# A change to a kernel

A Trainium2 kernel in Tile for eight cores. Each change is traced through the code before it is run; then its result is given, and at the end why.

## The inputs

From the reference program:

~~~python
D_MODEL = 1024
BATCH = 1
SEQ = 1024
DEPTH = 1
CHUNK = 64
N_META = 16
D_MIX = D_MODEL
D_LRU = D_MIX // 2
D_ATT = D_MIX - D_LRU
N_ATT_HEADS = 4
ATT_VDIM = D_ATT // N_ATT_HEADS
ATT_QKDIM = ATT_VDIM // 2
D_QK = N_ATT_HEADS * 2 * ATT_QKDIM
ROT_DIM = ATT_QKDIM // 4
ROPE_THETA = 500000.0
N_LRU_BLOCKS = 8
LRU_BLOCK = D_LRU // N_LRU_BLOCKS
CONV_W = 4
LRU_C = 8.0
Q_BLOCK = 128
EPS = 1e-6
SUBLN_EPS = 1e-5
D_IN = 2 * D_QK + D_ATT + D_ATT + D_LRU + D_LRU
kernel_name = "hybrid_diffattn_rglru_meta_chunk_causal"
_first_inputs = setup_float32
_narrow_inputs = setup_float32
~~~

The reference program's inputs, by name, type and shape, before any split over the cores:

~~~text
x: bfloat16 [1, 1024, 1024]
meta_tokens: bfloat16 [16, 1024]
norm_w: bfloat16 [1, 1024]
w_in: bfloat16 [1, 1024, 3072]
conv_w: bfloat16 [1, 4, 512]
conv_b: bfloat16 [1, 512]
w_rgate: bfloat16 [1, 8, 64, 64]
b_rgate: bfloat16 [1, 512]
w_igate: bfloat16 [1, 8, 64, 64]
b_igate: bfloat16 [1, 512]
lru_L: bfloat16 [1, 512]
lambda_q1: bfloat16 [1, 64]
lambda_k1: bfloat16 [1, 64]
lambda_q2: bfloat16 [1, 64]
lambda_k2: bfloat16 [1, 64]
subln_w: bfloat16 [1, 128]
w_out: bfloat16 [1, 1024, 1024]
final_norm_w: bfloat16 [1024]
~~~

## The kernel

This version passes the check below.

~~~python
import numpy as np
import concourse.bass as bass
import concourse.tile as tile
from concourse import mybir
from concourse.libnrt import PhysicalAddress, get_dma_mask_from_physical, logical_to_physical_core_id
AF = mybir.ActivationFunctionType
OP = mybir.AluOpType
AX = mybir.AxisListType
BF = mybir.dt.bfloat16
F32 = mybir.dt.float32
EIGHT = ("core_a", "core_b", "hbm")
LAM_INIT = 0.2
EPS = 1e-6
SUBLN_EPS = 1e-5
T = 1040
H = 528
BIG = -1.0e30
def input_shard_spec():
    return {
        "x": (None, EIGHT, None),
        "conv_w": (None, None, EIGHT),
        "conv_b": (None, EIGHT),
        "w_rgate": (None, EIGHT, None, None),
        "b_rgate": (None, EIGHT),
        "w_igate": (None, EIGHT, None, None),
        "b_igate": (None, EIGHT),
        "lru_L": (None, EIGHT),
    }
def _bf16(a):
    import ml_dtypes
    return np.ascontiguousarray(np.asarray(a, np.float32).astype(ml_dtypes.bfloat16))
def _consts():
    c = np.zeros((128, 256), np.float32)
    c[:, 0:128] = np.eye(128)
    for b in (0, 64):
        for i in range(8):
            c[b + i + 8, 128 + b + i] = -1.0
            c[b + i, 128 + b + i + 8] = 1.0
    return c
def _mask_rows():
    m = np.zeros((32, T + 1024), np.float32)
    m[0, 0:T] = 1.0
    for j in range(8):
        m[1 + j, 16 + 128 * j + 64:16 + 128 * j + 128] = BIG
        m[1 + j, T + 128 * j:T + 128 * j + 64] = 1.0
    return m
def _rope_rows():
    pos = np.arange(T, dtype=np.float32)
    inv = np.power(np.float32(500000.0), -np.arange(0, 16, 2, dtype=np.float32) / np.float32(16))
    ang = pos[:, None] * inv[None, :].astype(np.float32)
    cos, sin = np.cos(ang).T, np.sin(ang).T
    return np.stack([np.concatenate([cos, cos]), np.concatenate([sin, sin])], axis=1)
def kernel(tc, ins, outs):
    nc = tc.nc
    groups = [list(range(8))]
    pid = nc.partition_id()
    head = pid // 2
    par = pid % 2
    cst = nc.inline_tensor(_bf16(_consts()), name="cst_tab")
    mask_d = nc.inline_tensor(_bf16(_mask_rows()), name="mask_tab")
    rope_d = nc.inline_tensor(_bf16(_rope_rows()), name="rope_tab")
    fac_d = nc.inline_tensor(np.array([[1.0, 0.0], [0.0, 1.0]], np.float32), name="fac_tab")
    x, out = ins["x"], outs[0]
    w_in, w_out = ins["w_in"], ins["w_out"]
    PE, ACT, DVE, POOL = mybir.EngineType.PE, mybir.EngineType.Activation, mybir.EngineType.DVE, mybir.EngineType.Pool
    with tc.sbuf_pool(name="sb", bufs=1) as sb, \
         tc.psum_pool(name="ps", bufs=1) as ps, \
         nc.allow_non_contiguous_dma(reason="small vectors"):
        order = tc.manual_schedule(engines={PE, ACT, DVE, POOL})
        order.__enter__()
        def S(shape, dt, name, bufs=None):
            if bufs is None:
                return sb.tile(shape, dt, name=name)
            return sb.tile(shape, dt, name=name, tag=name, bufs=bufs)
        def big(shape=(128, 1024), dt=F32):
            return ps.tile(list(shape), dt, name="big", tag="big", bufs=2)
        def gen(shape, dt=F32):
            return ps.tile(list(shape), dt, name="gen", tag="gen", bufs=4)
        x_nat = S([128, 1024], BF, "x_nat")
        nc.sync.dma_start(out=x_nat[:, 0:256], in_=x[0, :, 0:256])
        nw8 = S([8, 128], BF, "nw8")
        nc.sync.dma_start(out=nw8[:], in_=ins["norm_w"][0, :].rearrange("(k p) -> k p", p=128))
        nc.sync.dma_start(out=x_nat[:, 256:1024], in_=x[0, :, 256:1024])
        cc = S([128, 256], BF, "cc")
        ident, perm = cc[:, 0:128], cc[:, 128:256]
        ones = S([128, 128], BF, "ones")
        nc.gpsimd.memset(ones[:], 1.0)
        nc.gpsimd.affine_select(out=ident, in_=ones[:], pattern=[[1, 128]], compare_op=OP.is_equal, fill=0.0, base=0, channel_multiplier=-1)
        nc.scalar.preload_act_table_set("natural_log_exp_and_others")
        w3 = w_in[0, :, :].rearrange("(k p) c -> p k c", p=128)
        wl = S([128, 8, 128], BF, "wl")
        wqk = S([128, 8, 128], BF, "wqk")
        for ks_ in (slice(0, 4), slice(4, 8)):
            for b, (w, c) in enumerate(((wl, 2048), (wl, 2560), (wqk, 0), (wqk, 512))):
                e = nc.scalar if w is wl and ks_.start == 0 else nc.sync
                e.dma_start(out=w[:, ks_, 64 * (b % 2):64 * (b % 2) + 64], in_=w3[:, ks_, bass.ds(pid * 64 + c, 64)])
        xm = S([16, 1024], BF, "xm")
        nc.gpsimd.dma_start(out=xm[:], in_=ins["meta_tokens"][:, :])
        nwb = S([16, 1024], BF, "nwb")
        nc.gpsimd.dma_start(out=nwb[:], in_=ins["norm_w"][0:1, :].to_broadcast([16, 1024]))
        sr = S([8, 2, 64], BF, "sr")
        wri = S([128, 128], BF, "wri")
        rt = S([128, 2, T], BF, "rt")
        kqT = S([128, T + 1024], BF, "kqT")
        kT, qT = kqT[:, 0:T], kqT[:, T:T + 1024]
        lq = S([128, 4, 64], BF, "lq")
        fab = S([128, 2], F32, "fab")
        sw = S([128, 128], BF, "sw")
        nc.vector.memset(rt[:, 0, :], 1.0)
        nc.vector.memset(rt[:, 1, :], 0.0)
        eps_t = S([128, 3], F32, "eps_t")
        nc.vector.memset(eps_t[:, 0:1], EPS)
        nc.vector.memset(eps_t[:, 1:2], SUBLN_EPS)
        nc.vector.memset(eps_t[:, 2:3], 1e-36)
        nmz = S([128, 8, 128], BF, "nmz")
        junk = S([128, 1024], BF, "junk")
        junk2 = S([128, 512], BF, "junk2")
        pieces = ((0, 1), (1, 2), (3, 3), (6, 2))
        where = {k0 + j: (n, j) for n, (k0, kn) in enumerate(pieces) for j in range(kn)}
        uT = [S([128, kn, 128], BF, f"uT{i}") for i, (k0, kn) in enumerate(pieces)]
        ev = [S([128, 8, kn, 128], BF, f"ev{i}") for i, (k0, kn) in enumerate(pieces)]
        pn = gen([128, 8], BF)
        nc.tensor.transpose(pn[:], nw8[:], cc[0:8, 0:8])
        nwT = S([128, 8], F32, "nwT")
        nc.vector.tensor_copy(out=nwT[:], in_=pn[:])
        for i, (k0, kn) in enumerate(pieces):
            tp = gen([128, 3, 128], BF)
            for j in range(kn):
                k = k0 + j
                nc.tensor.transpose(tp[:, j, :], x_nat[:, 128 * k:128 * k + 128], ident)
            for j in range(kn):
                k = k0 + j
                if k % 2 == 0:
                    nc.vector.tensor_scalar(out=uT[i][:, j, :], in0=tp[:, j, :], scalar1=nwT[:, k:k + 1], scalar2=None, op0=OP.mult)
                else:
                    nc.scalar.activation(out=uT[i][:, j, :], in_=tp[:, j, :], func=AF.Copy, scale=nwT[:, k:k + 1])
        st = S([128, 4], F32, "st")
        nc.scalar.activation(out=junk[:, 0:512], in_=x_nat[:, 0:512], func=AF.Square, accum_out=st[:, 0:1])
        nc.vector.tensor_tensor_reduce(out=junk2[:], in0=x_nat[:, 512:1024], in1=x_nat[:, 512:1024], scale=1.0, scalar=1024.0 * EPS,
                                       op0=OP.mult, op1=OP.add, accum_out=st[:, 1:2])
        nc.vector.tensor_tensor(out=st[:, 2:3], in0=st[:, 0:1], in1=st[:, 1:2], op=OP.add)
        nc.scalar.activation(out=st[:, 3:4], in_=st[:, 2:3], func=AF.Ln, scale=1.0 / 1024)
        nc.scalar.activation(out=st[:, 3:4], in_=st[:, 3:4], func=AF.Exp, scale=-0.5)
        rs = st[:, 3:4]
        rh = S([128, 2], BF, "rh")
        nc.vector.tensor_copy(out=rh[:, 0:1], in_=rs)
        nc.vector.tensor_tensor(out=rh[:, 1:2], in0=rs, in1=rh[:, 0:1], op=OP.subtract)
        rs5 = S([128, 1], F32, "rs5")
        nc.vector.tensor_scalar(out=rs5[:], in0=rs, scalar1=0.5, scalar2=None, op0=OP.mult)
        wu = big()
        for j in range(3):
            nc.tensor.matmul(wu[:, 0:512], x_nat[:, 0:128], x_nat[:, 0:512], start=True, stop=True)
        rr = S([2, 128], BF, "rr")
        ra_rs = S([2, 8, 128], BF, "ra_rs")
        on2 = S([2, 128], BF, "on2")
        nc.vector.memset(on2[:], 1.0)
        NP = len(pieces)
        pl = big()
        pk = big()
        def proj(k):
            n, j = where[k]
            for w, p in ((wl, pl), (wqk, pk)):
                for hf in range(2):
                    nc.tensor.matmul(p[:, 512 * hf:512 * hf + 512], w[:, k, :], ev[n][:, 4 * hf:4 * hf + 4, j, :], start=(k == 0), stop=(k == 7))
        def st_rr():
            ptr = gen([2, 128], BF)
            nc.tensor.transpose(ptr[:], rh[:], ident)
            nc.vector.tensor_copy(out=rr[:], in_=ptr[:])
        with tc.collective(replica_groups=groups, shared_outs=[e[:] for e in ev] + [ra_rs[:]], sems=NP + 1) as cl:
            for i in range(NP):
                inc = cl.remote_dma_broadcast_einops(ev[i][:], uT[i][:], remote_sem=cl.sems[i], repeat="R p k t -> S p R k t")
            nc.gpsimd.dma_start(out=sr[0:4, :, :], in_=ins["conv_w"][0, :, :].unsqueeze(1).to_broadcast([4, 2, 64]))
            for i, n in enumerate(("conv_b", "b_rgate", "b_igate", "lru_L")):
                nc.gpsimd.dma_start(out=sr[4 + i:5 + i, :, :], in_=ins[n][0:1, :].unsqueeze(1).to_broadcast([1, 2, 64]))
            for i in range(NP):
                cl.wait_inc(cl.sems[i], inc, acquire=[ev[i][:]])
                if i == 0:
                    proj(0)
                    st_rr()
                    incr = cl.remote_dma_broadcast_einops(ra_rs[:], rr[:], remote_sem=cl.sems[NP], repeat="R p t -> S p R t")
            cl.wait_inc(cl.sems[NP], incr, acquire=[ra_rs[:]])
        nc.sync.dma_start(out=perm, in_=cst[:, 128:256])
        nc.sync.dma_start(out=rt[0:16, :, :], in_=rope_d[:, :, :])
        nc.sync.dma_start(out=rt[64:80, :, :], in_=rope_d[:, :, :])
        nc.sync.dma_start(out=kqT[64:96, :], in_=mask_d[:, :])
        for i, n in enumerate(("w_rgate", "w_igate")):
            nc.sync.dma_start(out=wri[:, 64 * i:64 * i + 64], in_=ins[n][0, :, :, :].to_broadcast([2, 64, 64]))
        nc.vector.memset(kqT[96:128, :], 0.0)
        nc.gpsimd.memset(nmz[:], 0.0)
        wg = S([128, 8, 512], BF, "wg")
        wvh = S([128, 8, 128], BF, "wvh")
        wo = S([128, 8, 1024], BF, "wo")
        fw = S([128, 1024], BF, "fw")
        def st_meta():
            tpm = gen([128, 8, 16], BF)
            for k in range(8):
                nc.tensor.transpose(tpm[:, k, :], um[:, 128 * k:128 * k + 128], cc[0:16, 0:16])
            umT = S([128, 8, 16], BF, "umT")
            nc.vector.tensor_copy(out=umT[:], in_=tpm[:])
            return umT
        sm0 = S([16, 2], F32, "sm0")
        nc.scalar.activation(out=junk[0:16, :], in_=xm[:], func=AF.Square, accum_out=sm0[:, 0:1])
        nc.scalar.activation(out=sm0[:, 1:2], in_=sm0[:, 0:1], func=AF.Ln, scale=1.0 / 1024, bias=eps_t[0:16, 0:1])
        nc.scalar.activation(out=sm0[:, 1:2], in_=sm0[:, 1:2], func=AF.Exp, scale=-0.5)
        um = S([16, 1024], BF, "um")
        nc.vector.scalar_tensor_tensor(out=um[:], in0=xm[:], scalar=sm0[:, 1:2], in1=nwb[:], op0=OP.mult, op1=OP.mult)
        wv = S([128, 8, 512], BF, "wv")
        nc.scalar.dma_start(out=wv[:], in_=w3[:, :, 1024:1536])
        for i, n in enumerate(("lambda_q1", "lambda_k1", "lambda_q2", "lambda_k2")):
            nc.sync.dma_start(out=lq[:, i, :], in_=ins[n][0:1, :].to_broadcast([128, 64]))
        nc.sync.dma_start(out=fab[:], in_=fac_d[bass.ds(par, 1), :].to_broadcast([128, 2]))
        nc.sync.dma_start(out=sw[:], in_=ins["subln_w"][0:1, :].to_broadcast([128, 128]))
        for k in range(1, 4):
            proj(k)
        umT = st_meta()
        proj(4)
        proj(5)
        rx = [gen([128, 512]) for hf in range(2)]
        for hf in range(2):
            nc.tensor.matmul(rx[hf][:], on2[:], ra_rs[:, 4 * hf:4 * hf + 4, :], start=True, stop=True)
        rxs = S([128, 1024], F32, "rxs")
        for hf in range(2):
            nc.scalar.activation(out=rxs[:, 512 * hf:512 * hf + 512], in_=rx[hf][:], func=AF.Copy)
        proj(6)
        psr = gen([128, 8])
        nc.tensor.matmul(psr[:], sr[:].rearrange("p a c -> p (a c)"), cc[0:8, 0:8], start=True, stop=True)
        svf = S([128, 8], F32, "svf")
        nc.vector.tensor_copy(out=svf[:], in_=psr[:])
        dg = S([64, 4, 64], BF, "dg")
        for j in range(4):
            nc.gpsimd.tensor_scalar(out=dg[:, j, :], in0=cc[0:64, 0:64], scalar1=svf[0:64, j:j + 1], scalar2=None, op0=OP.mult)
        hb = S([128, 2], F32, "hb")
        nc.vector.tensor_scalar(out=hb[:], in0=svf[:, 5:7], scalar1=0.5, scalar2=None, op0=OP.mult)
        L = svf[:, 7:8]
        spt = S([128, 8], F32, "spt")
        nc.vector.tensor_scalar(out=spt[:, 5:6], in0=L, scalar1=-1.0, scalar2=None, op0=OP.mult)
        nc.vector.tensor_tensor(out=spt[:, 0:1], in0=L, in1=spt[:, 5:6], op=OP.min)
        nc.scalar.activation(out=spt[:, 1:2], in_=spt[:, 0:1], func=AF.Exp)
        nc.vector.tensor_scalar(out=spt[:, 2:3], in0=spt[:, 1:2], scalar1=1.0, scalar2=None, op0=OP.add)
        nc.scalar.activation(out=spt[:, 3:4], in_=spt[:, 2:3], func=AF.Ln)
        nc.vector.tensor_scalar(out=spt[:, 4:5], in0=spt[:, 2:3], scalar1=-1.0, scalar2=None, op0=OP.add)
        nc.vector.tensor_tensor(out=spt[:, 4:5], in0=spt[:, 1:2], in1=spt[:, 4:5], op=OP.subtract)
        nc.vector.tensor_tensor(out=spt[:, 3:4], in0=spt[:, 3:4], in1=spt[:, 4:5], op=OP.add)
        nc.vector.tensor_scalar(out=spt[:, 5:6], in0=L, scalar1=-1.0, scalar2=0.0, op0=OP.mult, op1=OP.max)
        nc.vector.tensor_tensor(out=spt[:, 3:4], in0=spt[:, 3:4], in1=spt[:, 5:6], op=OP.add)
        sp4 = S([128, 2], F32, "sp4")
        nc.vector.tensor_scalar(out=sp4[:, 0:1], in0=spt[:, 3:4], scalar1=4.0, scalar2=None, op0=OP.mult)
        nc.vector.tensor_scalar(out=sp4[:, 1:2], in0=spt[:, 3:4], scalar1=-4.0, scalar2=None, op0=OP.mult)
        nc.scalar.preload_act_table_set("exp_and_others")
        proj(7)
        def proj_m(w):
            pt = gen([128, 16])
            for k in range(8):
                nc.tensor.matmul(pt[:], w[:, k, :], umT[:, k, :], start=(k == 0), stop=(k == 7))
            return pt
        lxb = S([128, 3 + T], BF, "lxb")
        nc.gpsimd.memset(lxb[:, 0:3], 0.0)
        pm = proj_m(wl)
        nc.vector.tensor_copy(out=lxb[0:64, 3:19], in_=pm[0:64, :])
        kq0 = S([128, T], BF, "kq0")
        pm = proj_m(wqk)
        nc.vector.tensor_copy(out=kq0[:, 0:16], in_=pm[:])
        def evac(dst, o, src, hf):
            nc.vector.tensor_tensor(out=dst[:, o + 512 * hf:o + 512 * hf + 512], in0=src[:, 512 * hf:512 * hf + 512], in1=rxs[:, 512 * hf:512 * hf + 512], op=OP.mult)
        evac(kq0, 16, pk, 0)
        va = S([128, 8, 130], BF, "va")
        vo = S([128, 4, 2, 130], BF, "vo")
        nc.gpsimd.memset(vo[:, :, :, 128:130], 1.0)
        vm = S([128, 130], BF, "vm")
        nc.gpsimd.memset(vm[:], 0.0)
        nc.gpsimd.memset(vm[0:16, 128:129], 1.0)
        def st_v():
            pv = gen([128, 4, 128])
            for k in range(8):
                n, j = where[k]
                nc.tensor.matmul(pv[:].rearrange("p a b -> p (a b)"), uT[n][:, j, :], wv[:, k, :], start=(k == 0), stop=(k == 7))
            nc.scalar.activation(out=vo[:, :, 0, 0:128], in_=pv[:], func=AF.Copy, scale=rs)
            nc.vector.tensor_scalar(out=vo[:, :, 1, 0:128], in0=pv[:], scalar1=rs, scalar2=None, op0=OP.mult)
        def st_vm():
            pm = gen([16, 128])
            for k in range(8):
                nc.tensor.matmul(pm[:], umT[:, k, :], wvh[:, k, :], start=(k == 0), stop=(k == 7))
            nc.vector.tensor_copy(out=vm[0:16, 0:128], in_=pm[:])
        order.__exit__(None, None, None)
        order = tc.manual_schedule(engines={ACT, POOL})
        order.__enter__()
        kc = S([128, T], BF, "kc")
        ks = S([128, T], BF, "ks")
        prm = gen([128, 16])
        nc.tensor.matmul(prm[:], perm, kq0[:, 0:16], start=True, stop=True)
        nc.vector.tensor_tensor(out=ks[:, 0:16], in0=prm[:], in1=rt[:, 1, 0:16], op=OP.mult)
        def rope(hf):
            lo, hi, xlo = 528 * hf, 528 + 512 * hf, 16 + 512 * hf
            prp = gen([128, 512])
            nc.tensor.matmul(prp[:], perm, kq0[:, xlo:hi], start=True, stop=True)
            nc.vector.tensor_tensor(out=kc[:, lo:hi], in0=kq0[:, lo:hi], in1=rt[:, 0, lo:hi], op=OP.mult)
            nc.vector.tensor_tensor(out=ks[:, xlo:hi], in0=prp[:], in1=rt[:, 1, xlo:hi], op=OP.mult)
            nc.vector.tensor_tensor(out=kT[0:64, lo:hi], in0=kc[64:128, lo:hi], in1=ks[64:128, lo:hi], op=OP.add)
            nc.vector.tensor_tensor(out=qT[0:64, 512 * hf:512 * hf + 512], in0=kc[0:64, xlo:hi], in1=ks[0:64, xlo:hi], op=OP.add)
        evac(lxb, 19, pl, 0)
        rope(0)
        evac(lxb, 19, pl, 1)
        evac(kq0, 16, pk, 1)
        st_v()
        with tc.collective(replica_groups=groups, shared_outs=[va[:]], sems=1) as cl:
            inc = cl.remote_dma_broadcast_einops(va[:], vo[:].rearrange("p a b c -> p (a b) c"), remote_sem=cl.sems[0], rearrange="R p S c -> S p R c")
            cl.wait_inc(cl.sems[0], inc, acquire=[va[:]])
        nc.gpsimd.tensor_copy(out=wvh[0:1, 0, 0:1], in_=vo[0:1, 0, 0, 0:1])
        nc.gpsimd.tensor_copy(out=wg[0:1, 0, 0:1], in_=vo[0:1, 0, 0, 0:1])
        nc.sync.dma_start(out=wvh[:], in_=w3[:, :, bass.ds(head * 128 + 1024, 128)])
        nc.sync.dma_start(out=wg[:], in_=w3[:, :, 1536:2048])
        nc.gpsimd.tensor_copy(out=wo[:, 0, 0:1], in_=vo[:, 0, 0, 0:1])
        nc.gpsimd.tensor_copy(out=wo[:, 4, 0:1], in_=vo[:, 0, 0, 0:1])
        nc.gpsimd.tensor_copy(out=fw[0:1, 0:1], in_=vo[0:1, 0, 0, 0:1])
        wol = w_out[0, 512:1024, :].rearrange("(r s c) f -> r c s f", r=8, s=4)
        for r in range(8):
            nc.sync.dma_start(out=wo[16 * r:16 * r + 16, 4:8, :], in_=wol[r])
        nc.sync.dma_start(out=wo[:, 0:4, :], in_=w_out[0, 0:512, :].rearrange("(h p) f -> p h f", p=128))
        nc.sync.dma_start(out=fw[:], in_=ins["final_norm_w"][:].rearrange("(o f) -> o f", o=1).to_broadcast([128, 1024]))
        sgl = S([128, 1024], BF, "sgl")
        nc.scalar.activation(out=sgl[64:128, :], in_=lxb[64:128, 19:19 + 1024], func=AF.Tanh, scale=0.5)
        W = H // 2
        xc = S([128, 2, W], BF, "xc")
        for c in range(2):
            pc = gen([128, W])
            for b in range(2):
                o = 512 * b + W * c
                for j in range(4):
                    nc.tensor.matmul(pc[64 * b:64 * b + 64, :], dg[:, j, :], lxb[0:64, o + j:o + j + W], start=(j == 0), stop=(j == 3))
            nc.scalar.activation(out=xc[:, c, :], in_=pc[:], func=AF.Identity, bias=svf[:, 4:5])
        rope(1)
        sg2 = S([128, 512], F32, "sg2")
        def st_sg2(b):
            cs = slice(512 * b, 512 * b + 512)
            nc.vector.scalar_tensor_tensor(out=sg2[64 * b:64 * b + 64, :], in0=sgl[64:128, cs], scalar=1.0, in1=lxb[64:128, 19 + 512 * b:531 + 512 * b], op0=OP.add, op1=OP.mult)
        tg = S([128, 512], F32, "tg")
        swf = S([128, 128], F32, "swf")
        G = S([128, 4, 128], F32, "G")
        gate_psum = []
        def st_gate_mm():
            pgt = gen([128, 512])
            gate_psum.append(pgt)
            for k in range(8):
                n, j = where[k]
                nc.tensor.matmul(pgt[:], uT[n][:, j, :], wg[:, k, :], start=(k == 0), stop=(k == 7))
        def st_lam():
            lt = S([128, 64], F32, "lt")
            ls = S([128, 4], F32, "ls")
            for i in range(2):
                nc.vector.tensor_tensor(out=lt[:], in0=lq[:, 2 * i, :], in1=lq[:, 2 * i + 1, :], op=OP.mult)
                nc.vector.tensor_reduce(out=ls[:, i:i + 1], in_=lt[:], axis=AX.X, op=OP.add)
            nc.scalar.activation(out=ls[:, 0:2], in_=ls[:, 0:2], func=AF.Exp)
            nc.vector.tensor_scalar(out=ls[:, 2:3], in0=ls[:, 1:2], scalar1=ls[:, 0:1], scalar2=-LAM_INIT, op0=OP.subtract, op1=OP.add)
            fac = S([128, 1], F32, "fac")
            nc.vector.scalar_tensor_tensor(out=fac[:], in0=ls[:, 2:3], scalar=fab[:, 1:2], in1=fab[:, 0:1], op0=OP.mult, op1=OP.add)
            return fac
        def st_gate_act():
            pgt = gate_psum[0]
            nc.scalar.preload_act_table_set("exp_and_others")
            nc.gpsimd.tensor_scalar(out=swf[:], in0=sw[:], scalar1=0.5 * (1.0 - LAM_INIT), scalar2=rs, op0=OP.mult, op1=OP.mult)
            nc.scalar.activation(out=tg[:], in_=pgt[:], func=AF.Tanh, scale=rs5[:])
            nc.scalar.preload_act_table_set("natural_log_exp_and_others")
        SC = 0.125
        mxm = S([128, 8], F32, "mxm")
        kmT = S([128, 128], BF, "kmT")
        nc.gpsimd.memset(kmT[:], 0.0)
        nc.gpsimd.tensor_copy(out=kmT[:, 0:16], in_=kT[:, 0:16])
        oo = S([128, 8, 128], BF, "oo")
        probs = {}
        def meta_max(hf):
            smm = gen([128, 4, 16])
            for i in range(4):
                q0 = 512 * hf + 128 * i
                nc.tensor.matmul(smm[:, i, :], qT[:, q0:q0 + 128], kT[:, 0:16], start=True, stop=True)
            nc.vector.tensor_reduce(out=mxm[:, 4 * hf:4 * hf + 4], in_=smm[:], axis=AX.X, op=OP.max, negate=True)
        def st_scores(i):
            qs = slice(128 * i, 128 * i + 128)
            nk = 128 * (i + 1)
            p = gen([128, 512]) if i < 4 else big()
            for a in range(0, nk, 512):
                b = min(a + 512, nk)
                nc.tensor.matmul(p[:, a:b], qT[:, qs], kT[:, 16 + a:16 + b], start=True, stop=True)
            mx = S([128, 1], F32, "mx", 3)
            nc.vector.tensor_reduce(out=mx[:], in_=p[:, 0:nk], axis=AX.X, op=OP.max, negate=True)
            nc.vector.tensor_tensor(out=nmz[:, i, 64:65], in0=mx[:], in1=mxm[:, i:i + 1], op=OP.min)
        def st_row(i):
            pr = gen([128, 128])
            nc.tensor.matmul(pr[:], nmz[:, i, :], ident, start=True, stop=True)
            nc.scalar.activation(out=qT[64:65, 128 * i:128 * i + 128], in_=pr[64:65, :], func=AF.Copy)
        def st_probs(i):
            qs = slice(128 * i, 128 * i + 128)
            P = S([128, 9, 128], BF, "P", 3)
            p = gen([128, 4, 128]) if i < 3 else big((128, 8, 128))
            for j in range(i + 1):
                nc.tensor.matmul(p[:, j, :], kT[:, 16 + 128 * j:144 + 128 * j], qT[:, qs], start=True, stop=True)
            if i < 7:
                nc.tensor.matmul(p[:, i + 1, :], kmT[:], qT[:, qs], start=True, stop=True)
                nc.scalar.activation(out=P[:, 0:i + 2, :], in_=p[:, 0:i + 2, :], func=AF.Exp, scale=SC)
            else:
                pe = gen([128, 128])
                nc.tensor.matmul(pe[:], kmT[:], qT[:, qs], start=True, stop=True)
                nc.scalar.activation(out=P[:, 0:8, :], in_=p[:], func=AF.Exp, scale=SC)
                nc.scalar.activation(out=P[:, 8, :], in_=pe[:], func=AF.Exp, scale=SC)
            probs[i] = P
        def st_av(i):
            P = probs[i]
            o = gen([128, 132])
            for j in range(i + 1):
                nc.tensor.matmul(o[:, 0:129], P[:, j, :], va[:, j, 0:129], start=(j == 0), stop=False)
            nc.tensor.matmul(o[:, 0:129], P[:, i + 1, :], vm[:, 0:129], start=False, stop=True)
            rc = S([128, 1], F32, "rc", 2)
            nc.vector.reciprocal(out=rc[:], in_=o[:, 128:129])
            nc.vector.tensor_scalar(out=oo[:, i, :], in0=o[:, 0:128], scalar1=rc[:], scalar2=fac[:], op0=OP.mult, op1=OP.mult)
        th = S([128, H], F32, "th")
        aa = S([128, H], F32, "aa")
        tr = []
        def st_gates():
            for g in range(2):
                t_ = S([128, H], F32, f"tri{g}")
                for c in range(2):
                    pg = gen([128, W])
                    for b in (0, 64):
                        nc.tensor.matmul(pg[b:b + 64, :], wri[b:b + 64, 64 * g:64 * g + 64], xc[b:b + 64, c, :], start=True, stop=True)
                    nc.scalar.activation(out=t_[:, W * c:W * c + W], in_=pg[:], func=AF.Tanh, scale=0.5, bias=hb[:, g:g + 1])
                tr.append(t_)
        ix = S([128, H], F32, "ix")
        a2 = S([128, H], F32, "a2")
        m2 = S([128, H], F32, "m2")
        mu = S([128, H], F32, "mu")
        bb = S([128, H], F32, "bb")
        def st_th():
            nc.scalar.activation(out=th[:], in_=tr[0][:], func=AF.Tanh, scale=sp4[:, 0:1], bias=sp4[:, 0:1])
            nc.scalar.activation(out=aa[:], in_=tr[0][:], func=AF.Exp, scale=sp4[:, 1:2], bias=sp4[:, 1:2])
            nc.gpsimd.tensor_tensor(out=a2[:], in0=aa[:], in1=aa[:], op=OP.mult)
            nc.gpsimd.tensor_scalar(out=a2[:], in0=a2[:], scalar1=1.0, scalar2=None, op0=OP.add)
            nc.gpsimd.tensor_tensor(out=m2[:], in0=a2[:], in1=th[:], op=OP.mult)
            nc.gpsimd.memset(m2[0:64, 0:1], 1.0)
            nc.gpsimd.tensor_scalar(out=ix[:], in0=tr[1][:], scalar1=1.0, scalar2=0.25, op0=OP.add, op1=OP.mult)
            nc.gpsimd.tensor_tensor(out=ix[:], in0=ix[:], in1=xc[:].rearrange("p c w -> p (c w)"), op=OP.mult)
        def st_mu():
            nc.scalar.preload_act_table_set("natural_log_exp_and_others")
            nc.scalar.activation(out=mu[:], in_=m2[:], func=AF.Ln, bias=eps_t[:, 2:3])
            nc.scalar.activation(out=mu[:], in_=mu[:], func=AF.Exp, scale=0.5)
            nc.gpsimd.tensor_tensor(out=bb[:], in0=mu[:], in1=ix[:], op=OP.mult)
        hh = S([128, H], F32, "hh")
        h0 = S([128, 1], F32, "h0")
        yg = S([64, 1024], BF, "yg")
        def st_scan(b):
            if b == 0:
                nc.vector.tensor_tensor_scan(out=hh[0:64, :], data0=aa[0:64, :], data1=bb[0:64, :], initial=0.0, op0=OP.mult, op1=OP.add)
                nc.vector.tensor_copy(out=h0[64:128, :], in_=hh[0:64, H - 1:H])
            else:
                nc.vector.tensor_tensor_scan(out=hh[64:128, 16:H], data0=aa[64:128, 16:H], data1=bb[64:128, 16:H], initial=h0[64:128, :], op0=OP.mult, op1=OP.add)
            bs = slice(64 * b, 64 * b + 64)
            nc.gpsimd.tensor_tensor(out=yg[:, 512 * b:512 * b + 512], in0=hh[bs, 16:H], in1=sg2[bs, :], op=OP.mult)
        st_gates()
        st_th()
        fac = st_lam()
        meta_max(0)
        st_scores(0)
        st_scores(1)
        st_row(0)
        st_scores(2)
        st_scores(3)
        meta_max(1)
        st_row(1)
        st_probs(0)
        st_row(2)
        st_probs(1)
        st_scores(4)
        st_row(3)
        st_probs(2)
        st_scores(5)
        st_vm()
        st_sg2(0)
        st_sg2(1)
        st_row(4)
        st_probs(3)
        st_av(0)
        st_scores(6)
        st_row(5)
        st_av(1)
        st_mu()
        st_scores(7)
        st_probs(4)
        st_av(2)
        st_row(6)
        st_av(3)
        st_probs(5)
        st_row(7)
        st_scan(0)
        st_av(4)
        st_probs(6)
        st_scan(1)
        st_av(5)
        st_probs(7)
        st_av(6)
        st_av(7)
        st_gate_mm()
        st_gate_act()
        ra = S([128, 8, 128], BF, "ra")
        rl = S([128, 4, 128], BF, "rl")
        with tc.collective(replica_groups=groups, shared_outs=[ra[:], rl[:]], sems=2) as cl:
            inc1 = cl.remote_dma_broadcast_einops(rl[:], yg[:], remote_sem=cl.sems[1], rearrange="R (s c) (S t) -> S (R c) s t", sizes={"s": 4, "t": 128})
            inc0 = cl.remote_dma_broadcast_einops(ra[:], oo[:], remote_sem=cl.sems[0], rearrange="R p S c -> S p R c")
            cl.wait_inc(cl.sems[1], inc1, acquire=[rl[:]])
            cl.wait_inc(cl.sems[0], inc0, acquire=[ra[:]])
        order.__exit__(None, None, None)
        parts = ((0, 512), (512, 768), (768, 1024))
        po = [gen([128, c1 - c0]) for c0, c1 in parts]
        for n, (c0, c1) in enumerate(parts):
            nc.tensor.matmul(po[n][:], ident, x_nat[:, c0:c1], start=True, stop=False)
            for i in range(4):
                nc.tensor.matmul(po[n][:], rl[:, i, :], wo[:, 4 + i, c0:c1], start=False, stop=False)
        dd = S([128, 4, 128], F32, "dd")
        fs = S([128, 12], F32, "fs")
        for h2 in range(2):
            nc.vector.tensor_tensor(out=dd[:, 2 * h2:2 * h2 + 2, :], in0=ra[:, 4 * h2:4 * h2 + 4:2, :], in1=ra[:, 4 * h2 + 1:4 * h2 + 4:2, :], op=OP.add)
        nc.vector.scalar_tensor_tensor(out=G[:].rearrange("p a b -> p (a b)"), in0=tg[:], scalar=1.0, in1=gate_psum[0][:], op0=OP.add, op1=OP.mult)
        nc.gpsimd.tensor_tensor(out=G[:], in0=G[:], in1=swf[:].unsqueeze(1).to_broadcast([128, 4, 128]), op=OP.mult)
        for h in range(4):
            if h < 2:
                nc.scalar.activation(out=junk[:, 0:128], in_=dd[:, h, :], func=AF.Square, accum_out=fs[:, h:h + 1])
            else:
                nc.vector.tensor_tensor_reduce(out=junk2[:, 0:128], in0=dd[:, h, :], in1=dd[:, h, :], scale=1.0, scalar=0.0,
                                               op0=OP.mult, op1=OP.add, accum_out=fs[:, h:h + 1])
        nc.vector.tensor_tensor(out=dd[:], in0=dd[:], in1=G[:], op=OP.mult)
        nc.scalar.activation(out=fs[:, 4:8], in_=fs[:, 0:4], func=AF.Ln, scale=1.0 / 128, bias=eps_t[:, 1:2])
        nc.scalar.activation(out=fs[:, 4:8], in_=fs[:, 4:8], func=AF.Exp, scale=-0.5)
        on = S([128, 4, 128], BF, "on")
        aT = S([128, 4, 128], BF, "aT")
        pa = big((128, 4, 128), BF)
        for h2 in range(2):
            for h in (2 * h2, 2 * h2 + 1):
                if h % 2 == 0:
                    nc.vector.tensor_scalar(out=on[:, h, :], in0=dd[:, h, :], scalar1=fs[:, 4 + h:5 + h], scalar2=None, op0=OP.mult)
                else:
                    nc.scalar.activation(out=on[:, h, :], in_=dd[:, h, :], func=AF.Copy, scale=fs[:, 4 + h:5 + h])
                nc.tensor.transpose(pa[:, h, :], on[:, h, :], ident)
            if h2 == 0:
                nc.vector.tensor_copy(out=aT[:, 0:2, :], in_=pa[:, 0:2, :])
            else:
                nc.scalar.activation(out=aT[:, 2:4, :], in_=pa[:, 2:4, :], func=AF.Copy)
        ex = S([128, 1024], F32, "ex")
        for n, (c0, c1) in enumerate(parts):
            for h in range(4):
                nc.tensor.matmul(po[n][:], aT[:, h, :], wo[:, h, c0:c1], start=False, stop=(h == 3))
            nc.scalar.activation(out=junk[:, c0:c1], in_=po[n][:], func=AF.Square, accum_out=fs[:, 8 + n:9 + n])
            if n == 2:
                nc.vector.tensor_reduce(out=fs[:, 11:12], in_=fs[:, 8:11], axis=AX.X, op=OP.add)
            nc.vector.tensor_tensor(out=ex[:, c0:c1], in0=po[n][:], in1=fw[:, c0:c1], op=OP.mult)
        nc.scalar.activation(out=fs[:, 11:12], in_=fs[:, 11:12], func=AF.Ln, scale=1.0 / 1024, bias=eps_t[:, 0:1])
        nc.scalar.activation(out=fs[:, 11:12], in_=fs[:, 11:12], func=AF.Exp, scale=-0.5)
        NF = 4
        FW = 1024 // NF
        fin = [S([128, FW], BF, f"fin{i}") for i in range(NF)]
        allo = [S([128, 8, FW], BF, f"allo{i}") for i in range(NF)]
        for i in range(NF):
            cs = slice(FW * i, FW * i + FW)
            nc.vector.tensor_scalar(out=fin[i][:], in0=ex[:, cs], scalar1=fs[:, 11:12], scalar2=None, op0=OP.mult)
        ov = out[0, :, :].rearrange("(r p) f -> p r f", p=128)
        with tc.collective(replica_groups=groups, shared_outs=[a[:] for a in allo], sems=NF) as cl:
            for arm in tc.SwitchCoreId([mybir.EngineType.Pool, mybir.EngineType.SP], n=256):
                rank = arm.logical % 8
                phys = [logical_to_physical_core_id(arm.logical - rank + r, arm.node_id_4) for r in range(8)]
                to = PhysicalAddress.from_phys(phys[0], node_id=arm.node_id_4)
                masks = [get_dma_mask_from_physical(p, phys[0]) for p in phys]
                arrivals = sum(m.bit_count() for m in masks)
                for i in range(NF):
                    cl.remote_dma(allo[i][:, rank, :], fin[i][:], remote_sem=cl.sems[i], pid=to.pnc, routing_id=to.rid, dma_engine_mask=masks[rank])
                if rank == 0:
                    for i in range(NF):
                        cl.wait_inc(cl.sems[i], arrivals, acquire=[allo[i][:]])
                        nc.sync.dma_start(out=ov[:, :, FW * i:FW * i + FW], in_=allo[i][:])
~~~

## The check

Each version is built for the chip and then run in the instruction-level simulator with its race detector on. The run must end, and the outputs must be finite and agree with the reference within bounds. A version can fail by a data race, a semaphore race, a deadlock, NaN or inf, wrong values, a read of memory that it has not written, or a refusal by the build. The simulator fills memory that was never written with NaN and refuses most reads of bytes that still belong to an earlier tile. Tile gives a tile its slot at its first write; tiles of one tag take their slots in the order in which the code first writes them, while other ready work may be reordered; a deadlock over slots is found when the kernel is built.

## Change 1, to the kernel above

~~~diff
--- before.py
+++ after.py
@@ -106,6 +106,13 @@
         lq = S([128, 4, 64], BF, "lq")
         fab = S([128, 2], F32, "fab")
         sw = S([128, 128], BF, "sw")
+        wz = S([128, 512], BF, "wz")
+        nc.vector.memset(wz[:], 1.0)
+        wu = big()
+        def warm(n):
+            for j in range(n):
+                nc.tensor.matmul(wu[:, 0:512], wz[:, 0:128], wz[:], start=True, stop=True)
+        warm(4)
         nc.vector.memset(rt[:, 0, :], 1.0)
         nc.vector.memset(rt[:, 1, :], 0.0)
         eps_t = S([128, 3], F32, "eps_t")
@@ -128,6 +135,8 @@
             for j in range(kn):
                 k = k0 + j
                 nc.tensor.transpose(tp[:, j, :], x_nat[:, 128 * k:128 * k + 128], ident)
+            if i == 0:
+                warm(1)
             for j in range(kn):
                 k = k0 + j
                 if k % 2 == 0:
@@ -147,9 +156,7 @@
         nc.vector.tensor_tensor(out=rh[:, 1:2], in0=rs, in1=rh[:, 0:1], op=OP.subtract)
         rs5 = S([128, 1], F32, "rs5")
         nc.vector.tensor_scalar(out=rs5[:], in0=rs, scalar1=0.5, scalar2=None, op0=OP.mult)
-        wu = big()
-        for j in range(3):
-            nc.tensor.matmul(wu[:, 0:512], x_nat[:, 0:128], x_nat[:, 0:512], start=True, stop=True)
+        warm(3)
         rr = S([2, 128], BF, "rr")
         ra_rs = S([2, 8, 128], BF, "ra_rs")
         on2 = S([2, 128], BF, "on2")
@@ -159,7 +166,7 @@
         pk = big()
         def proj(k):
             n, j = where[k]
-            for w, p in ((wl, pl), (wqk, pk)):
+            for w, p in ((wl, pl), (wqk, pk)) if k < 7 else ((wqk, pk), (wl, pl)):
                 for hf in range(2):
                     nc.tensor.matmul(p[:, 512 * hf:512 * hf + 512], w[:, k, :], ev[n][:, 4 * hf:4 * hf + 4, j, :], start=(k == 0), stop=(k == 7))
         def st_rr():
@@ -205,7 +212,8 @@
         um = S([16, 1024], BF, "um")
         nc.vector.scalar_tensor_tensor(out=um[:], in0=xm[:], scalar=sm0[:, 1:2], in1=nwb[:], op0=OP.mult, op1=OP.mult)
         wv = S([128, 8, 512], BF, "wv")
-        nc.scalar.dma_start(out=wv[:], in_=w3[:, :, 1024:1536])
+        for k in (0, 4):
+            nc.sync.dma_start(out=wv[:, k:k + 4, :], in_=w3[:, k:k + 4, 1024:1536])
         for i, n in enumerate(("lambda_q1", "lambda_k1", "lambda_q2", "lambda_k2")):
             nc.sync.dma_start(out=lq[:, i, :], in_=ins[n][0:1, :].to_broadcast([128, 64]))
         nc.sync.dma_start(out=fab[:], in_=fac_d[bass.ds(par, 1), :].to_broadcast([128, 2]))
@@ -215,6 +223,18 @@
         umT = st_meta()
         proj(4)
         proj(5)
+        def proj_m(w):
+            pt = gen([128, 16])
+            for k in range(8):
+                nc.tensor.matmul(pt[:], w[:, k, :], umT[:, k, :], start=(k == 0), stop=(k == 7))
+            return pt
+        lxb = S([128, 3 + T], BF, "lxb")
+        nc.gpsimd.memset(lxb[:, 0:3], 0.0)
+        pm = proj_m(wl)
+        nc.vector.tensor_copy(out=lxb[0:64, 3:19], in_=pm[0:64, :])
+        kq0 = S([128, T], BF, "kq0")
+        pm = proj_m(wqk)
+        nc.vector.tensor_copy(out=kq0[:, 0:16], in_=pm[:])
         rx = [gen([128, 512]) for hf in range(2)]
         for hf in range(2):
             nc.tensor.matmul(rx[hf][:], on2[:], ra_rs[:, 4 * hf:4 * hf + 4, :], start=True, stop=True)
@@ -227,55 +247,54 @@
         svf = S([128, 8], F32, "svf")
         nc.vector.tensor_copy(out=svf[:], in_=psr[:])
         dg = S([64, 4, 64], BF, "dg")
-        for j in range(4):
+        def st_dg(j):
             nc.gpsimd.tensor_scalar(out=dg[:, j, :], in0=cc[0:64, 0:64], scalar1=svf[0:64, j:j + 1], scalar2=None, op0=OP.mult)
         hb = S([128, 2], F32, "hb")
         nc.vector.tensor_scalar(out=hb[:], in0=svf[:, 5:7], scalar1=0.5, scalar2=None, op0=OP.mult)
         L = svf[:, 7:8]
         spt = S([128, 8], F32, "spt")
-        nc.vector.tensor_scalar(out=spt[:, 5:6], in0=L, scalar1=-1.0, scalar2=None, op0=OP.mult)
-        nc.vector.tensor_tensor(out=spt[:, 0:1], in0=L, in1=spt[:, 5:6], op=OP.min)
+        nc.gpsimd.tensor_scalar(out=spt[:, 5:6], in0=L, scalar1=-1.0, scalar2=None, op0=OP.mult)
+        nc.gpsimd.tensor_tensor(out=spt[:, 0:1], in0=L, in1=spt[:, 5:6], op=OP.min)
+        st_dg(0)
+        st_dg(1)
         nc.scalar.activation(out=spt[:, 1:2], in_=spt[:, 0:1], func=AF.Exp)
-        nc.vector.tensor_scalar(out=spt[:, 2:3], in0=spt[:, 1:2], scalar1=1.0, scalar2=None, op0=OP.add)
+        nc.gpsimd.tensor_scalar(out=spt[:, 2:3], in0=spt[:, 1:2], scalar1=1.0, scalar2=None, op0=OP.add)
+        st_dg(2)
+        st_dg(3)
         nc.scalar.activation(out=spt[:, 3:4], in_=spt[:, 2:3], func=AF.Ln)
-        nc.vector.tensor_scalar(out=spt[:, 4:5], in0=spt[:, 2:3], scalar1=-1.0, scalar2=None, op0=OP.add)
-        nc.vector.tensor_tensor(out=spt[:, 4:5], in0=spt[:, 1:2], in1=spt[:, 4:5], op=OP.subtract)
-        nc.vector.tensor_tensor(out=spt[:, 3:4], in0=spt[:, 3:4], in1=spt[:, 4:5], op=OP.add)
-        nc.vector.tensor_scalar(out=spt[:, 5:6], in0=L, scalar1=-1.0, scalar2=0.0, op0=OP.mult, op1=OP.max)
-        nc.vector.tensor_tensor(out=spt[:, 3:4], in0=spt[:, 3:4], in1=spt[:, 5:6], op=OP.add)
+        nc.gpsimd.tensor_scalar(out=spt[:, 4:5], in0=spt[:, 2:3], scalar1=-1.0, scalar2=None, op0=OP.add)
+        nc.gpsimd.tensor_tensor(out=spt[:, 4:5], in0=spt[:, 1:2], in1=spt[:, 4:5], op=OP.subtract)
+        nc.gpsimd.tensor_tensor(out=spt[:, 3:4], in0=spt[:, 3:4], in1=spt[:, 4:5], op=OP.add)
+        nc.gpsimd.tensor_scalar(out=spt[:, 5:6], in0=L, scalar1=-1.0, scalar2=0.0, op0=OP.mult, op1=OP.max)
+        nc.gpsimd.tensor_tensor(out=spt[:, 3:4], in0=spt[:, 3:4], in1=spt[:, 5:6], op=OP.add)
         sp4 = S([128, 2], F32, "sp4")
-        nc.vector.tensor_scalar(out=sp4[:, 0:1], in0=spt[:, 3:4], scalar1=4.0, scalar2=None, op0=OP.mult)
-        nc.vector.tensor_scalar(out=sp4[:, 1:2], in0=spt[:, 3:4], scalar1=-4.0, scalar2=None, op0=OP.mult)
-        nc.scalar.preload_act_table_set("exp_and_others")
+        nc.gpsimd.tensor_scalar(out=sp4[:, 0:1], in0=spt[:, 3:4], scalar1=4.0, scalar2=None, op0=OP.mult)
+        nc.gpsimd.tensor_scalar(out=sp4[:, 1:2], in0=spt[:, 3:4], scalar1=-4.0, scalar2=None, op0=OP.mult)
         proj(7)
-        def proj_m(w):
-            pt = gen([128, 16])
-            for k in range(8):
-                nc.tensor.matmul(pt[:], w[:, k, :], umT[:, k, :], start=(k == 0), stop=(k == 7))
-            return pt
-        lxb = S([128, 3 + T], BF, "lxb")
-        nc.gpsimd.memset(lxb[:, 0:3], 0.0)
-        pm = proj_m(wl)
-        nc.vector.tensor_copy(out=lxb[0:64, 3:19], in_=pm[0:64, :])
-        kq0 = S([128, T], BF, "kq0")
-        pm = proj_m(wqk)
-        nc.vector.tensor_copy(out=kq0[:, 0:16], in_=pm[:])
         def evac(dst, o, src, hf):
             nc.vector.tensor_tensor(out=dst[:, o + 512 * hf:o + 512 * hf + 512], in0=src[:, 512 * hf:512 * hf + 512], in1=rxs[:, 512 * hf:512 * hf + 512], op=OP.mult)
         evac(kq0, 16, pk, 0)
+        nc.scalar.preload_act_table_set("exp_and_others")
         va = S([128, 8, 130], BF, "va")
         vo = S([128, 4, 2, 130], BF, "vo")
         nc.gpsimd.memset(vo[:, :, :, 128:130], 1.0)
         vm = S([128, 130], BF, "vm")
         nc.gpsimd.memset(vm[:], 0.0)
         nc.gpsimd.memset(vm[0:16, 128:129], 1.0)
-        def st_v():
-            pv = gen([128, 4, 128])
-            for k in range(8):
+        pv = gen([128, 4, 128])
+        def st_v(ks_):
+            for k in ks_:
                 n, j = where[k]
                 nc.tensor.matmul(pv[:].rearrange("p a b -> p (a b)"), uT[n][:, j, :], wv[:, k, :], start=(k == 0), stop=(k == 7))
-            nc.scalar.activation(out=vo[:, :, 0, 0:128], in_=pv[:], func=AF.Copy, scale=rs)
-            nc.vector.tensor_scalar(out=vo[:, :, 1, 0:128], in0=pv[:], scalar1=rs, scalar2=None, op0=OP.mult)
+            if k == 7:
+                for c in range(2):
+                    nc.scalar.activation(out=vo[:, :, c, 0:128], in_=pv[:], func=AF.Copy, scale=rs)
+        st_v((0,))
+        prm = gen([128, 16])
+        nc.tensor.matmul(prm[:], perm, kq0[:, 0:16], start=True, stop=True)
+        prp = gen([128, 512])
+        nc.tensor.matmul(prp[:], perm, kq0[:, 16:528], start=True, stop=True)
+        st_v(range(1, 8))
         def st_vm():
             pm = gen([16, 128])
             for k in range(8):
@@ -286,22 +305,22 @@
         order.__enter__()
         kc = S([128, T], BF, "kc")
         ks = S([128, T], BF, "ks")
-        prm = gen([128, 16])
-        nc.tensor.matmul(prm[:], perm, kq0[:, 0:16], start=True, stop=True)
         nc.vector.tensor_tensor(out=ks[:, 0:16], in0=prm[:], in1=rt[:, 1, 0:16], op=OP.mult)
         def rope(hf):
             lo, hi, xlo = 528 * hf, 528 + 512 * hf, 16 + 512 * hf
-            prp = gen([128, 512])
-            nc.tensor.matmul(prp[:], perm, kq0[:, xlo:hi], start=True, stop=True)
+            if hf == 0:
+                pr = prp
+            else:
+                pr = gen([128, 512])
+                nc.tensor.matmul(pr[:], perm, kq0[:, xlo:hi], start=True, stop=True)
             nc.vector.tensor_tensor(out=kc[:, lo:hi], in0=kq0[:, lo:hi], in1=rt[:, 0, lo:hi], op=OP.mult)
-            nc.vector.tensor_tensor(out=ks[:, xlo:hi], in0=prp[:], in1=rt[:, 1, xlo:hi], op=OP.mult)
+            nc.vector.tensor_tensor(out=ks[:, xlo:hi], in0=pr[:], in1=rt[:, 1, xlo:hi], op=OP.mult)
             nc.vector.tensor_tensor(out=kT[0:64, lo:hi], in0=kc[64:128, lo:hi], in1=ks[64:128, lo:hi], op=OP.add)
             nc.vector.tensor_tensor(out=qT[0:64, 512 * hf:512 * hf + 512], in0=kc[0:64, xlo:hi], in1=ks[0:64, xlo:hi], op=OP.add)
+        rope(0)
         evac(lxb, 19, pl, 0)
-        rope(0)
+        evac(kq0, 16, pk, 1)
         evac(lxb, 19, pl, 1)
-        evac(kq0, 16, pk, 1)
-        st_v()
         with tc.collective(replica_groups=groups, shared_outs=[va[:]], sems=1) as cl:
             inc = cl.remote_dma_broadcast_einops(va[:], vo[:].rearrange("p a b c -> p (a b) c"), remote_sem=cl.sems[0], rearrange="R p S c -> S p R c")
             cl.wait_inc(cl.sems[0], inc, acquire=[va[:]])
@@ -344,15 +363,15 @@
                 n, j = where[k]
                 nc.tensor.matmul(pgt[:], uT[n][:, j, :], wg[:, k, :], start=(k == 0), stop=(k == 7))
         def st_lam():
-            lt = S([128, 64], F32, "lt")
+            lt = S([128, 2, 64], F32, "lt")
             ls = S([128, 4], F32, "ls")
             for i in range(2):
-                nc.vector.tensor_tensor(out=lt[:], in0=lq[:, 2 * i, :], in1=lq[:, 2 * i + 1, :], op=OP.mult)
-                nc.vector.tensor_reduce(out=ls[:, i:i + 1], in_=lt[:], axis=AX.X, op=OP.add)
+                nc.gpsimd.tensor_tensor(out=lt[:, i, :], in0=lq[:, 2 * i, :], in1=lq[:, 2 * i + 1, :], op=OP.mult)
+                nc.scalar.activation(out=lt[:, i, :], in_=lt[:, i, :], func=AF.Copy, accum_out=ls[:, i:i + 1])
             nc.scalar.activation(out=ls[:, 0:2], in_=ls[:, 0:2], func=AF.Exp)
-            nc.vector.tensor_scalar(out=ls[:, 2:3], in0=ls[:, 1:2], scalar1=ls[:, 0:1], scalar2=-LAM_INIT, op0=OP.subtract, op1=OP.add)
+            nc.gpsimd.tensor_scalar(out=ls[:, 2:3], in0=ls[:, 1:2], scalar1=ls[:, 0:1], scalar2=-LAM_INIT, op0=OP.subtract, op1=OP.add)
             fac = S([128, 1], F32, "fac")
-            nc.vector.scalar_tensor_tensor(out=fac[:], in0=ls[:, 2:3], scalar=fab[:, 1:2], in1=fab[:, 0:1], op0=OP.mult, op1=OP.add)
+            nc.gpsimd.tensor_scalar(out=fac[:], in0=ls[:, 2:3], scalar1=fab[:, 1:2], scalar2=fab[:, 0:1], op0=OP.mult, op1=OP.add)
             return fac
         def st_gate_act():
             pgt = gate_psum[0]
~~~

### Trace

1. The diff in order.
 - New `wz` (SBUF, 1024 B); `wu` (tag `big`) is allocated earlier and `warm` runs 4, 1 and 3 times in place of three matmuls on `x_nat`.
 - `proj(7)` does `pk` before `pl`.
 - `wv` is loaded in two halves on `nc.sync`.
 - `proj_m`, `lxb`, `kq0` and the two `pm` tiles (tag `gen`) move ahead of `rx`.
 - The `spt`/`sp4` arithmetic moves to Pool, with `dg` interleaved; the `exp_and_others` preload moves later.
 - `st_v` is split around `prm` and `prp`; both `vo` copies go to ACT.
 - `rope(0)` uses the early `prp`; the `evac` calls are reordered.
 - `st_lam` moves to Pool and ACT, and `lt` becomes `[128,2,64]`.

2. Warm-up. `nc.vector.memset(wz[:], 1.0)` writes all 512 columns before `wz[:, 0:128]` and `wz[:]` are read. The moving operand is 512 wide and the output is 512 fp32, one bank. Does the earlier `wu` upset `big`, with two slots? First writes run `wu`, `pl`, `pk`, as before. `pk` needs `wu` freed; the last `wu` access is `warm(3)`, which precedes `proj(0)` on the manually ordered PE. `wu` is never read, so each `start=True` overwrite harms nothing. No cycle here.

3. `proj(7)`. Python parses `for w, p in A if k < 7 else B` as a conditional iterable. For k=0 the order is wl, wqk with `start`; k=3 has neither flag; k=7 is wqk, wl with `stop`. Each half of `pl` and `pk` is its own 2 KiB bank, four in all. The Trainium skill's PSUM page limits `first_mm` clearing to the bank written, so changing the order of the groups loses no sum.

4. `wv`. k=0 covers rows 0..3 and k=4 rows 4..7 of dim 1; together they are all eight. Partition remains dim 0. The reader is `wv[:, k, :]` in `st_v`, ordered after the DMAs by tracked dependence. The SP transfers ahead of it depend on early memsets only (`rt`), so nothing in that queue waits on `st_v`.

5. Moved meta projections. `umT = st_meta()` is bound before `proj_m` is defined, and `umT` is copied by DVE. `wl` and `wqk` have all eight k loaded by their DMAs. `lxb[:, 0:3]` is zeroed by Pool and `lxb[0:64, 3:19]` comes from `pm`; these are disjoint. `lxb[64:128, 3:19]` stays unwritten: is it read? The convolution reads `lxb[0:64, ...]`; Tanh and `st_sg2` start at column 19. It is not read.

6. `gen` slots, four. First writes: pn, tp0..tp3, ptr, tpm, pm, pm, rx0, rx1, psr, pv, prm, prp. At `psr` the four latest are pm, pm, rx0, rx1; the first pm is freed by the DVE copy to `lxb`, which comes before the `svf` copy in DVE order. At `pv`, the second pm has been freed by the `kq0` copy. At `prm` and `prp`, rx0 and rx1 are freed by the ACT `rxs` copies, which need only `ra_rs` and `on2`. Could ACT stall before them? They precede `spt` Exp in ACT order. After `prp`, the live tiles are pv, prm, prp: three of four. pv is freed by ACT after k=7, prm and prp by DVE `ks`. Then come pc0, pc1 and the second rope tile, evacuated by ACT and DVE. No slot cycle exists.

7. Pool/ACT ping-pong. Pool: spt5, spt0, dg0, dg1, spt2, dg2, dg3, spt4, ... ACT: Exp, then Ln. Exp needs spt0; spt2 needs Exp; Ln needs spt2; `spt[:, 3:4]` on Pool needs Ln. Each waits on an earlier item only. `svf` comes from PE `psr` and a DVE copy, neither waiting for Pool. All operands are SBUF, so Pool's lack of PSUM access is not touched. Values: min(L,-L), exp, 1+e, the log correction and max(-L,0) keep their formulas and order. Every operand stays on its own partitions, so the core-to-core staleness described for Pool does not arise. `sp4` is complete before `st_th`.

8. Tables. `natural_log_exp_and_others` serves Exp and Ln of `spt`; the preload of `exp_and_others` now follows both and precedes the later Tanh. In between ACT runs only Copy, a filler in every set.

9. `st_v((0,))` opens pv with `start`; then `prm` and `prp` open groups; then k=1..7 accumulate into pv. Would their `start` clear pv's bits? All three are live together, and PSUM tiles are padded to a bank, so they occupy different banks. The first call leaves k=0, so no evacuation; the second ends at k=7 and writes `vo[:, :, 0, 0:128]` and `vo[:, :, 1, 0:128]`. Columns 128:130 are the Pool memset. `vo` is complete before the broadcast, which tracks those writers.

10. `prp` reads `kq0[:, 16:528]`: `evac(kq0, 16, pk, 0)` writes exactly 16..527, earlier on DVE, needing pk's `stop` and `rxs`. `prm` reads 0:16 from `pm`. `perm` arrives by DMA. PE waits at `prp` for DVE, and DVE waits for `proj(7)`, already issued on PE.

11. `rope`. Only `pr` is assigned inside, so `prp` is the outer tile. For hf=0, lo=0, hi=528, xlo=16, matching `prp`'s 512 columns. For hf=1, lo=xlo=528, hi=1040, with a new tile; `evac(kq0, 16, pk, 1)` writes 528..1039 first. Both `lxb` halves precede the convolution.

12. `st_lam`. i=0 multiplies lq 0 and 1 into `lt[:, 0, :]`, and Copy sums 64 values into `ls[:, 0:1]`; i=1 uses 2 and 3. In-place Copy maps each element onto itself. The accumulator output is an ACTIVATE feature working along the free dim in fp32. `fac` = ls2·fab1 + fab0, the same as before, with two fp32 pointer scalars. Pool order is `ix`, lt0, lt1, ls2, fac; ACT is aa, Copy, Copy, Exp. Each cross wait points backwards.

13. Weighing. The riskiest new access is the interleaved pv group, closed by the separate bank per `gen` slot; next is Copy with `accum_out`, in line with the accumulator's description. Growth is 1280 B. No fault was found on any traced line, so the forecast is a clean run, with the residual risk at the builder's treatment of the new Pool and Copy forms.

Verdict before the run: it passes the check (chance of passing: 88 in 100).

### Result

The version was refused by the build.

~~~text
AssertionError: tensor_tensor on nc.gpsimd: min with in0 dt.float32, in1 dt.float32 and out dt.float32 has no Pool-engine datapath: with a floating-point out the Pool engine runs only pow, or add, subtract and mult on floating-point inputs (neuron-cc: NCC_IBIR766 "the Pool engine only supports pow/add/subtract/mult for float TensorTensor", or NCC_IXCG966 / NCC_IXCG083 when in0 is a 32- or 64-bit integer); use nc.vector.tensor_tensor
~~~

## Trying a fix

The build refuses a `tensor_tensor` on `nc.gpsimd` whose op is min with in0, in1 and out all `dt.float32`. For a floating-point out, the Pool engine runs only pow, add, subtract and mult in this instruction. The change moved the `spt` arithmetic to Pool, and with it `nc.gpsimd.tensor_tensor(out=spt[:, 0:1], in0=L, in1=spt[:, 5:6], op=OP.min)`; `L` is a column of the F32 tile `svf`, and `spt` is F32. The other `tensor_tensor` calls moved to Pool use subtract, add and mult. The repair can form min(L, -L) on an engine that has the op in this instruction, before the Exp reads it. Only this line returns to `nc.vector`, as the message proposes; the rest of the chain stays on Pool. The `OP.max` line is a `tensor_scalar`, which the message does not name.

~~~diff
--- before.py
+++ after.py
@@ -255,5 +255,5 @@
         spt = S([128, 8], F32, "spt")
         nc.gpsimd.tensor_scalar(out=spt[:, 5:6], in0=L, scalar1=-1.0, scalar2=None, op0=OP.mult)
-        nc.gpsimd.tensor_tensor(out=spt[:, 0:1], in0=L, in1=spt[:, 5:6], op=OP.min)
+        nc.vector.tensor_tensor(out=spt[:, 0:1], in0=L, in1=spt[:, 5:6], op=OP.min)
         st_dg(0)
         st_dg(1)
~~~

The min now runs where the passing kernel ran it. DVE waits there for Pool's first `spt[:, 5:6]`, which needs only the earlier DVE copy into `svf`; Exp then waits for DVE, so no cycle arises. Pool's later rewrite of `spt[:, 5:6]` is tracked against the DVE read. No space or slot count changes. The remaining risk is a second refusal that this one hid, above all of `tensor_scalar` with `OP.max` on Pool, or of Copy with `accum_out`. Chance of passing: 82 in 100.

The patched version passed the check.

The run confirms that the one float min was all the build refused. The `OP.max` `tensor_scalar` and the Copy with `accum_out` passed unchanged; the patched version was not run on a chip. The patch cures the fault for the check. It gives up one line of the move and adds a handover from Pool to DVE, which moving the first write of `spt[:, 5:6]` to `nc.vector` as well would avoid.

## Why change 1 failed

The deciding rule comes from the build's message: a two-tensor operation with a floating-point output runs on Pool only for a short list of operations, and min is not among them. Before the change the line stood on `nc.vector`, and the kernel's own Pool `tensor_tensor` calls all used `OP.mult`. The refusal comes at the build, so the simulator never runs the version.

On a chip. The build refuses this version, so no program exists and nothing reaches a chip.

The trace in hindsight. Step 7 went wrong. It listed "spt5, spt0" on Pool and went on to say "All operands are SBUF, so Pool's lack of PSUM access is not touched" and "min(L,-L) ... keep their formulas". It checked memory, order and values, and left out whether Pool runs the operation at all. The printed diff shows `op=OP.min` going from `nc.vector` to `nc.gpsimd` on `F32` tiles. The kernel's existing Pool `tensor_tensor` calls use only `OP.mult`, so nothing printed supported `min` there; that was a warning sign, though not the rule itself. Step 13 noticed the "new Pool and Copy forms" but left them as residual risk; the patched version shows that the Copy form and the Pool `tensor_scalar` with `OP.max` were no obstacle.

Step 7 is also false where it says of `psr` and the `svf` copy "neither waiting for Pool": `psr` multiplies `sr`, which `nc.gpsimd.dma_start` loads, by `cc[0:8, 0:8]`, which `nc.gpsimd.affine_select` writes. Both stand earlier in Pool's order than the `spt` lines, so no cycle follows.

To carry over. When a change moves a tensor_tensor from VectorE to Pool, check the operation together with its dtypes: by the build's message, with a floating-point output Pool runs only pow, or add, subtract and mult on floating-point inputs, so a float min is refused.
